# A change to a kernel

A Trainium2 kernel in Tile for eight cores. Each change is traced through the code before it is run; then its result is given, and at the end why.

## The inputs

From the reference program:

~~~python
D_MODEL = 1024
BATCH = 1
SEQ = 512
DEPTH = 1
CHUNK = 64
MIX_A_WIDTH = D_MODEL // 2
MIX_B_WIDTH = D_MODEL - MIX_A_WIDTH
A_GROUPS = 8
A_GROUP_DIM = MIX_A_WIDTH // A_GROUPS
A_BLOCK = 128
B_HEADS = 8
B_HEAD_DIM = MIX_B_WIDTH // B_HEADS
B_LEFT_CHUNKS = 8
B_BAND = (B_LEFT_CHUNKS + 1) * CHUNK
REL_CLIP = 128
PEER_HEADS = 8
PEER_NKEYS = 128
PEER_EXPERTS = PEER_NKEYS * PEER_NKEYS
PEER_QDIM = 256
PEER_HALF = PEER_QDIM // 2
PEER_TOPK = 16
PEER_TOKEN_BLOCK = 128
IN_COLS = 2 * MIX_A_WIDTH + 3 * MIX_B_WIDTH
EPS = 1e-6
NEG_INF = -1e30
kernel_name = "hybrid_gmlp_chunkattn_peer_block"
_drawn_inputs = setup_float32
def setup_float32(seed: int = 0) -> dict:
    key = jax.random.key(0)
    ks = jax.random.split(key, 16)
    f32 = jnp.float32
    nrm = lambda k, shape, sc: jax.random.normal(k, shape, f32) * sc
    return {
        "x": nrm(ks[0], (BATCH, SEQ, D_MODEL), 1.0),
        "ln_mix_g": 1.0 + nrm(ks[1], (DEPTH, D_MODEL), 0.02),
        "w_in": nrm(ks[2], (DEPTH, D_MODEL, IN_COLS), D_MODEL ** -0.5),
        "gmlp_norm_g": 1.0 + nrm(ks[3], (DEPTH, MIX_A_WIDTH), 0.02),
        "gmlp_w_s": nrm(ks[4], (DEPTH, A_GROUPS, A_BLOCK, A_BLOCK), A_BLOCK ** -0.5),
        "gmlp_b_s": 1.0 + nrm(ks[5], (DEPTH, A_GROUPS, A_BLOCK), 0.1),
        "q_norm_g": 1.0 + nrm(ks[6], (DEPTH, B_HEAD_DIM), 0.02),
        "k_norm_g": 1.0 + nrm(ks[7], (DEPTH, B_HEAD_DIM), 0.02),
        "rel_bias": nrm(ks[8], (DEPTH, B_HEADS, 2 * REL_CLIP + 1), 0.1),
        "w_out": nrm(ks[9], (DEPTH, D_MODEL, D_MODEL), D_MODEL ** -0.5),
        "ln_ffn_g": 1.0 + nrm(ks[10], (DEPTH, D_MODEL), 0.02),
        "peer_w_query": nrm(ks[11], (DEPTH, D_MODEL, PEER_HEADS * PEER_QDIM), D_MODEL ** -0.5),
        "peer_sub_keys": nrm(ks[12], (DEPTH, PEER_HEADS, 2, PEER_NKEYS, PEER_HALF), PEER_HALF ** -0.5),
        "peer_u": nrm(ks[13], (DEPTH, PEER_EXPERTS, D_MODEL), D_MODEL ** -0.5),
        "peer_v": nrm(ks[14], (DEPTH, PEER_EXPERTS, D_MODEL), 0.1),
    }
def setup_float32(seed=0):
    import zlib
    import numpy as np
    out = dict(_drawn_inputs(seed))
    spreads = {}
    factors = {'ln_mix_g': 3.742,
     'gmlp_norm_g': 23.152,
     'q_norm_g': 8.0,
     'k_norm_g': 8.0,
     'rel_bias': 23.138,
     'ln_ffn_g': 64.0,
     'gmlp_b_s': 3.573}
    for name, (base, spread) in spreads.items():
        noise = np.random.default_rng([zlib.crc32(name.encode()), seed]).standard_normal(out[name].shape)
        drawn = base * np.exp(spread * noise) if base else spread * noise
        out[name] = __import__('jax').numpy.asarray(drawn.astype(out[name].dtype))
    for name, factor in factors.items():
        out[name] = (out[name] * factor).astype(out[name].dtype)
    return out
def setup_inputs():
    return {k: jnp.asarray(v).astype(jnp.bfloat16) for k, v in setup_float32(0).items()}
~~~

## The kernel

This version passes the check below.

~~~python
import collections
import contextlib
import concourse.bass as bass
from concourse import mybir
F32 = mybir.dt.float32
BF = mybir.dt.bfloat16
FR = mybir.dt.float32r
FH = mybir.dt.float16
U32 = mybir.dt.uint32
I32 = mybir.dt.int32
AF = mybir.ActivationFunctionType
ALU = mybir.AluOpType
AX = mybir.AxisListType
ET = mybir.EngineType
GROUPS = [list(range(8))]
EPS = 1e-6
NT = 3
NEG = -1e30
STARTS = [0, 16, 24, 29, 33, 36, 38, 40] + list(range(42, 50))
COUNTS = [16, 8, 5, 4, 3, 2, 2, 2]
def input_shard_spec():
    c = ("core_a", "core_b", "hbm")
    return {
        "gmlp_norm_g": (None, c),
        "gmlp_w_s": (None, c, None, None),
        "gmlp_b_s": (None, c, None),
        "rel_bias": (None, c, None),
        "peer_w_query": (None, None, c),
        "peer_sub_keys": (None, c, None, None, None),
        "peer_u": (None, c, None),
        "peer_v": (None, c, None),
    }
def kernel(tc, ins, outs):
    with tc.manual_schedule(engines={ET.PE, ET.Activation, ET.DVE, ET.SP}):
        _body(tc, ins, outs)
def _body(tc, ins, outs):
    nc = tc.nc
    V, S, P, T, Y = nc.vector, nc.scalar, nc.gpsimd, nc.tensor, nc.sync
    def exchange(out, in_, stream, behind=(), **kw):
        block = nc.cur_bb.bb.instructions
        n = len(block)
        with tc.collective(replica_groups=GROUPS, shared_outs=[out], sems=1, stream=stream) as cc:
            (sem,) = cc.sems
            inc = cc.remote_dma_broadcast_einops(out, in_, remote_sem=sem, **kw)
            cc.wait_inc(sem, inc, acquire=[out])
        for first in behind:
            after(first, next(i for i in block[n:] if i.engine == ET.Pool), "ahead of the exchange on its engine")
        return block[-1]
    def inst(i):
        return i if isinstance(i, mybir.Instruction) else i.ins
    def after(first, then, reason):
        tc.add_manual_dep(inst(then), inst(first).name, mybir.DependencyInfo(mybir.DependencyClass.Sync, mybir.DependencyReason.DATA), reason=reason)
    with contextlib.ExitStack() as st:
        sb = st.enter_context(tc.tile_pool(name="sb", bufs=1))
        tk = st.enter_context(tc.tile_pool(name="tk", bufs=1))
        ps = st.enter_context(tc.tile_pool(name="ps", bufs=1, space=bass.MemoryType.PSUM))
        dr = st.enter_context(tc.tile_pool(name="dr", bufs=1, space=bass.MemoryType.DRAM))
        def psA(shape, dt, name):
            return ps.tile(shape, dt, name=name, tag="A", bufs=2)
        def psB(shape, dt, name):
            return ps.tile(shape, dt, name=name, tag="B", bufs=2)
        def psC(shape, dt, name):
            return ps.tile(shape, dt, name=name, tag="C", bufs=2)
        def psU(shape, dt, name):
            return ps.tile(shape, dt, name=name, tag="U", bufs=2)
        early = contextlib.ExitStack()
        er = early.enter_context(tc.tile_pool(name="early", bufs=1))
        first = contextlib.ExitStack()
        fr = first.enter_context(tc.tile_pool(name="first", bufs=1, side="right"))
        fill = collections.deque()
        def F(engines):
            for e in engines:
                if fill:
                    fill.popleft()(e)
        pid = S.partition_id()
        idb = sb.tile([128, 128], BF, name="idb")
        P.memset(idb[:], 1.0)
        P.affine_select(out=idb[:], in_=idb[:], pattern=[[-1, 128]], compare_op=ALU.is_equal, fill=0.0, base=0, channel_multiplier=1)
        flip = er.tile([128, 128], BF, name="flip")
        P.memset(flip[:], 1.0)
        P.affine_select(out=flip[:], in_=flip[:], pattern=[[1, 128]], compare_op=ALU.is_equal, fill=0.0, base=-127, channel_multiplier=1)
        vecs = sb.tile([32, 128], BF, name="vecs")
        V.memset(vecs[:], 0.0)
        x = [er.tile([128, 1024], BF, name="xin", tag="big", bufs=8) for _ in range(4)]
        def load_x(a):
            Y.dma_start(out=x[a][:], in_=ins["x"][0][128 * a:128 * a + 128, :])
        win = fr.tile([128, 8, 5, 64], BF, name="win")
        def load_w(eng, index, j):
            eng.dma_start(
                out=win[:, :, j, :],
                in_=ins["w_in"][0][:, bass.ds(index * 64 + 512 * j, 64)].rearrange("(k p) c -> p k c", p=128),
            )
        for j in (2, 3, 4):
            load_w(S, pid, j)
        rb = er.tile([1, 257], BF, name="rb")
        load_x(0)
        Y.dma_start(out=rb[:], in_=ins["rel_bias"][0])
        load_x(1)
        dum = sb.tile([1, 8], F32, name="dum")
        V.memset(dum[:], 0.0)
        S.activation(out=dum[:, 0:1], in_=dum[:, 1:2], func=AF.Gelu_apprx_tanh)
        pidy = Y.partition_id()
        load_w(Y, pidy, 0)
        load_w(Y, pidy, 1)
        ones = sb.tile([32, 128], F32, name="ones")
        V.memset(ones[:], 1.0)
        eps = sb.tile([128, 1], F32, name="eps")
        V.memset(eps[:], EPS)
        onesb = sb.tile([128, 128], BF, name="onesb")
        V.memset(onesb[:], 1.0)
        pw = sb.tile([128, 8], F32, name="pw")
        V.memset(pw[:], -0.5)
        idz = sb.tile([32, 32], BF, name="idz")
        V.tensor_copy(idz[:], idb[0:32, 0:32])
        cst = sb.tile([128, 2, 16], BF, name="cst")
        for j in range(16):
            V.memset(cst[:, 0, j:j + 1], float(STARTS[j]))
            V.memset(cst[:, 1, j:j + 1], float(STARTS[j] - (STARTS[j - 1] if j else 0)))
        sel = sb.tile([128, 3, 16], BF, name="sel")
        V.memset(sel[:], 0.0)
        with nc.allow_low_precision(reason="sum of one-hots"):
            V.tensor_reduce(out=sel[:, 1, :], in_=idb[:].rearrange("p (r t) -> p t r", t=16), axis=AX.X, op=ALU.add)
        erow = er.tile([1, 640], BF, name="erow")
        V.memset(erow[:, 639:640], 0.0)
        V.tensor_copy(erow[:, 0:383], rb[:, 256:257].to_broadcast([1, 383]))
        rev = bass.AP(rb[:].tensor, rb[:, 256:257].offset, [list(rb[:].ap[0]), [-1, 256]])
        V.tensor_copy(erow[:, 383:639], rev)
        escr = dr.tile([1, 640], BF, name="escr")
        Y.dma_start(out=escr[:], in_=erow[:])
        load_x(2)
        load_x(3)
        wsr = er.tile([128, 128], BF, name="wsr")
        Y.dma_start(out=wsr[:], in_=ins["gmlp_w_s"][0, 0])
        sk = er.tile([128, 2, 128], BF, name="sk")
        gvb = er.tile([128, 64], BF, name="gvb")
        Y.dma_start(out=gvb[:], in_=ins["gmlp_norm_g"][0].partition_broadcast(128))
        UT = sb.tile([128, 16, 8, 128], BF, name="UT")
        for i in range(NT):
            Y.dma_start_transpose(out=UT[:, i], in_=ins["peer_u"][0][128 * i:128 * i + 128, :])
            if i == 0:
                biasr = er.tile([128, 512], BF, name="biasr")
                eap = escr[:]
                bias_in = Y.dma_start(out=biasr[:], in_=bass.AP(eap.tensor, eap.offset, [[1, 128], [1, 512]]))
        P.dma_start(out=vecs[0:8, :], in_=ins["ln_mix_g"][0].rearrange("(k p) -> k p", p=128))
        P.dma_start(out=vecs[17:18, 0:64], in_=ins["q_norm_g"][0:1, :])
        P.dma_start(out=vecs[18:19, 0:64], in_=ins["k_norm_g"][0:1, :])
        P.dma_start(out=vecs[8:16, :], in_=ins["ln_ffn_g"][0].rearrange("(k p) -> k p", p=128))
        P.dma_start(out=vecs[16:17, :], in_=ins["gmlp_b_s"][0])
        idf = sb.tile([128, 128], F32, name="idf")
        P.tensor_copy(idf[:], idb[:])
        idr = sb.tile([128, 128], FR, name="idr")
        P.tensor_copy(idr[:], idf[:])
        warm = psA([128, 8, 128], BF, "warm")
        def dummy(n):
            for i in range(n):
                T.transpose(warm[:, i % 8, :], idb[:], idb[:])
        dummy(18)
        def warmup(n):
            w = psU([128, 8, 128], BF, "u_p")
            for i in range(n):
                T.transpose(w[:, i % 8, :], idb[:], idb[:])
        gcol = sb.tile([128, 32], F32, name="gcol")
        def rsqrt_mean(out, ss, n):
            V.tensor_scalar(out=out, in0=ss, scalar1=1.0 / n, scalar2=EPS, op0=ALU.mult, op1=ALU.add)
            return P.tensor_tensor(out=out, in0=out, in1=pw[0:out.shape[0], 0:out.free_size()], op=ALU.pow)
        wp = fr.tile([128, 8, 5, 64], FR, name="wp")
        for j in (2, 3, 4):
            P.tensor_copy(wp[:, :, j, :], win[:, :, j, :])
        def cast_w(j):
            S.activation(out=wp[:, :, j, :], in_=win[:, :, j, :], func=AF.Copy)
        ssx = er.tile([128, 4], F32, name="ssx")
        rx = er.tile([128, 4], F32, name="rx")
        junk = er.tile([128, 1024], BF, name="junk")
        uvg = er.tile([128, 4, 2, 64], F32, name="uvg")
        qkv = er.tile([128, 4, 3, 64], F32, name="qkv")
        va = er.tile([128, 4, 64], BF, name="va")
        ssv = [er.tile([128, 2], F32, name=f"ssv{h}") for h in range(2)]
        ssvr = [er.tile([128, 8, 2], F32, name=f"ssvr{h}") for h in range(2)]
        xT = [fr.tile([128, 8, 256], FR, name=f"xT{h}") for h in range(2)]
        xts = {}
        def transpose_x(a):
            xts[a] = psB([128, 8, 128], BF, "xt_p")
            for k in range(8):
                T.transpose(xts[a][:, k, :], x[a][:, 128 * k:128 * k + 128], idb[:])
        def evac_x(a, k0=0, k1=8):
            h, j = a // 2, a % 2
            V.tensor_tensor(out=xT[h][:, k0:k1, 128 * j:128 * j + 128], in0=xts[a][:, k0:k1, :], in1=gcol[:, k0:k1].unsqueeze(2).to_broadcast([128, k1 - k0, 128]), op=ALU.mult)
        def evac_x_act(a):
            h, j = a // 2, a % 2
            for k in range(8):
                S.activation(out=xT[h][:, k, 128 * j:128 * j + 128], in_=xts[a][:, k, :], func=AF.Copy, scale=gcol[:, k:k + 1])
        def square_x(a):
            S.activation(out=junk[:], in_=x[a][:], func=AF.Square, accum_out=ssx[:, a:a + 1])
        pps = {}
        def project_part(a, pool, name, j0, j1):
            h, j = a // 2, a % 2
            pp = pool([128, 512], F32, name)
            for k in range(8):
                T.matmul(pp[:, 0:64 * (j1 - j0)], lhsT=xT[h][:, k, 128 * j:128 * j + 128], rhs=wp[:, k, j0:j1, :].rearrange("p j c -> p (j c)"), start=(k == 0), stop=(k == 7))
            return pp
        def project_qkv(a):
            pps[a, 1] = project_part(a, psU, "qkv_p", 2, 5)[:, 0:192]
        def project_uv(a):
            pps[a, 0] = project_part(a, psA, "uv_p", 0, 2)[:, 0:128]
        def project(a):
            pp = project_part(a, psA, "proj_p", 0, 5)
            pps[a, 0], pps[a, 1] = pp[:, 0:128], pp[:, 128:320]
        def proj_act(a):
            h, j = a // 2, a % 2
            S.activation(out=uvg[:, a, :, :].rearrange("p j c -> p (j c)"), in_=pps[a, 0], func=AF.Gelu_apprx_tanh, scale=rx[:, a:a + 1])
            S.activation(out=junk[:, 0:64], in_=uvg[:, a, 1, :], func=AF.Square, accum_out=ssv[h][:, j:j + 1])
        def proj_dve(a):
            V.tensor_scalar(out=qkv[:, a, :, :].rearrange("p j c -> p (j c)"), in0=pps[a, 1], scalar1=rx[:, a:a + 1], scalar2=None, op0=ALU.mult)
        gqk = er.tile([64, 1], F32, name="gqk")
        gm1 = er.tile([128, 1], F32, name="gm1")
        gm2 = er.tile([1, 1], F32, name="gm2")
        wT = er.tile([128, 128], FR, name="wT")
        kyT = er.tile([128, 2, 128], FR, name="kyT")
        gmax = sb.tile([128, 1], F32, name="gmax")
        gsc = er.tile([128, 8], F32, name="gsc")
        ginv = er.tile([128, 1], F32, name="ginv")
        cps = {}
        def consts_a():
            gcol2_p = psC([128, 32], BF, "gcol2_p")
            T.transpose(gcol2_p[:], vecs[:], idb[0:32, 0:32])
            V.tensor_copy(gcol[:, 8:32], gcol2_p[:, 8:32])
            V.tensor_tensor(out=gqk[:], in0=gcol[0:64, 17:18], in1=gcol[0:64, 18:19], op=ALU.mult)
            V.tensor_reduce(out=gm1[:], in_=gcol[:, 8:16], axis=AX.X, op=ALU.max, apply_absolute_value=True)
        def consts_w():
            wt_p = psC([128, 128], BF, "wt_p")
            T.transpose(wt_p[:], wsr[:], idb[:])
            V.tensor_copy(wT[:], wt_p[:])
            V.memset(wT[64:128, 0:64].bitcast(F32), 0.0)
        def consts_b():
            gm_p = psC([1, 128], F32, "gm_p")
            T.transpose(gm_p[:], gm1[:], idf[:])
            V.tensor_reduce(out=gm2[:], in_=gm_p[:], axis=AX.X, op=ALU.max)
        def consts_d():
            sk_p = psC([128, 2, 128], BF, "sk_p")
            T.transpose(sk_p[:, 0, :], sk[:, 0, :], idb[:])
            T.transpose(sk_p[:, 1, :], sk[:, 1, :], idb[:])
            V.tensor_copy(kyT[:], sk_p[:])
        def consts_c():
            gmx_p = psC([128, 1], F32, "gmx_p")
            T.matmul(gmx_p[:], lhsT=ones[0:1, :], rhs=gm2[:], start=True, stop=True)
            V.tensor_scalar(out=gmax[:], in0=gmx_p[:], scalar1=1e-30, scalar2=None, op0=ALU.max)
            V.reciprocal(ginv[:], gmax[:])
            V.tensor_scalar(out=gsc[:], in0=gcol[:, 8:16], scalar1=ginv[:], scalar2=None, op0=ALU.mult)
        xo = []
        def load_small():
            Y.dma_start(out=sk[:], in_=ins["peer_sub_keys"][0, 0].rearrange("h k d -> k h d"))
            for h in range(2):
                xh = er.tile([32, 1024], BF, name=f"xo{h}")
                for j in range(2):
                    Y.dma_start(out=xh[16 * j:16 * j + 16, :], in_=ins["x"][0][bass.ds(pidy * 16 + 128 * (2 * h + j), 16), :])
                xo.append(xh)
        wo = er.tile([128, 8, 1024], BF, name="wo")
        wq = er.tile([128, 8, 256], BF, name="wq")
        def load_wo(pieces, then=None):
            for i, hf in pieces:
                d = Y.dma_start(
                    out=wo[64 * hf:64 * hf + 64, 4 * i:4 * i + 4, :],
                    in_=ins["w_out"][0][512 * hf + 256 * i:512 * hf + 256 * i + 256, :].rearrange("(r p) d -> p r d", p=64),
                )
                if then is not None:
                    after(then, d, "the exchange goes first")
        def load_wq(then):
            d = Y.dma_start(out=wq[:], in_=ins["peer_w_query"][0].rearrange("(k p) c -> p k c", p=128))
            after(then, d, "the exchange goes first")
        U = []
        def load_u(n, then=None):
            for _ in range(min(n, 16 - NT - len(U))):
                i = NT + len(U)
                ui = er.tile([128, 1024], BF, name="ui", tag="big", bufs=8)
                d = Y.dma_start(out=ui[:], in_=ins["peer_u"][0][128 * i:128 * i + 128, :])
                if then is not None:
                    after(then, d, "the exchange goes first")
                U.append(ui)
        def ut(i):
            def f(eng):
                u_p = psU([128, 8, 128], BF, "u_p")
                for k in range(8):
                    T.transpose(u_p[:, k, :], U[i - NT][:, 128 * k:128 * k + 128], idb[:])
                if eng == "v":
                    V.tensor_copy(UT[:, i], u_p[:])
                else:
                    S.activation(out=UT[:, i], in_=u_p[:], func=AF.Copy)
            return f
        for i in range(NT, 16):
            fill.append(ut(i))
        kT = er.tile([64, 512], FR, name="kT")
        rq, kn, qT, qkps = {}, {}, {}, {}
        pows = []
        kTs = []
        def norm_a(h):
            t0, t1 = 2 * h, 2 * h + 2
            sq = er.tile([128, 2, 2, 64], F32, name="sq", bufs=2)
            V.tensor_tensor(out=sq[:], in0=qkv[:, t0:t1, 0:2, :], in1=qkv[:, t0:t1, 0:2, :], op=ALU.mult)
            r = er.tile([128, 2, 2], F32, name="rqk", bufs=2)
            V.tensor_reduce(out=r[:].rearrange("p j a -> p a j"), in_=sq[:], axis=AX.X, op=ALU.add)
            V.tensor_scalar(out=r[:], in0=r[:], scalar1=1.0 / 64.0, scalar2=EPS, op0=ALU.mult, op1=ALU.add)
            for j in (1, 0):
                pows.append(P.tensor_tensor(out=r[:, j, :], in0=r[:, j, :], in1=pw[:, 0:2], op=ALU.pow))
            rq[h] = r
            qk_p = (psB if h else psC)([64, 2, 256], F32, "qk_p")
            for j in range(2):
                T.transpose(qk_p[:, 0, 128 * j:128 * j + 128], qkv[:, t0 + j, 0, :], idf[:])
            qkps[h] = qk_p
        def norm_q(h):
            q = er.tile([64, 256], FR, name="qT", bufs=2)
            V.tensor_scalar(out=q[:], in0=qkps[h][:, 0, :], scalar1=gqk[:], scalar2=0.125, op0=ALU.mult, op1=ALU.mult)
            qT[h] = q
        def norm_v(h):
            V.tensor_copy(va[:, 2 * h:2 * h + 2], qkv[:, 2 * h:2 * h + 2, 2, :])
        def norm_b(h):
            t0, t1 = 2 * h, 2 * h + 2
            kn[h] = kk = er.tile([128, 2, 64], F32, name="kn", bufs=2)
            V.tensor_tensor(out=kk[:], in0=qkv[:, t0:t1, 1, :], in1=rq[h][:, 1, :].unsqueeze(2).to_broadcast([128, 2, 64]), op=ALU.mult)
        def norm_c(h):
            kk = kn[h]
            for j in range(2):
                T.transpose(qkps[h][:, 1, 128 * j:128 * j + 128], kk[:, j, :], idf[:])
            kTs.append(S.activation(out=kT[:, 256 * h:256 * h + 256], in_=qkps[h][:, 1, :], func=AF.Copy))
        mix = [er.tile([128, 2, 128], F32, name=f"mix{h}") for h in range(2)]
        sps, prs, dens, maxes = {}, {}, {}, []
        def att_s(a):
            h, j = a // 2, a % 2
            n = 128 * (a + 1)
            s_p = psA([128, 512], F32, "s_p")
            T.matmul(s_p[:, 0:n], lhsT=qT[h][:, 128 * j:128 * j + 128], rhs=kT[:, 0:n], start=True, stop=True)
            sps[a] = s_p
        def att_max(a):
            h, j = a // 2, a % 2
            n = 128 * (a + 1)
            ss = er.tile([128, 512], F32, name="ss", bufs=2)
            V.scalar_tensor_tensor(out=ss[:, 0:n], in0=sps[a][:, 0:n], scalar=rq[h][:, 0, j:j + 1], in1=bias[:, 512 - n:512], op0=ALU.mult, op1=ALU.add)
            nmx = er.tile([128, 1], F32, name="nmx", bufs=2)
            den = er.tile([128, 1], F32, name="den", bufs=2)
            maxes.append(V.tensor_reduce(out=nmx[:], in_=ss[:, 0:n], axis=AX.X, op=ALU.max, negate=True))
            pr = er.tile([128, 512], BF, name="pr", bufs=2)
            S.activation(out=pr[:, 0:n], in_=ss[:, 0:n], func=AF.Exp, bias=nmx[:], accum_out=den[:])
            prs[a], dens[a] = pr, den
        def att_t(a):
            pT_p = (psB if h else psC)([128, 4, 128], BF, "pT_p")
            for i in range(a + 1):
                T.transpose(pT_p[:, i, :], prs[a][:, 128 * i:128 * i + 128], idb[:])
            pT = er.tile([128, 4, 128], BF, name="pT", bufs=2)
            V.tensor_copy(pT[:, 0:a + 1, :], pT_p[:, 0:a + 1, :])
            rden = er.tile([128, 1], F32, name="rden", bufs=2)
            V.reciprocal(rden[:], dens[a][:])
            prs[a], dens[a] = pT, rden
        def att_o(a):
            h, j = a // 2, a % 2
            o_p = psC([128, 64], F32, "o_p")
            for i in range(a + 1):
                T.matmul(o_p[:], lhsT=prs[a][:, i, :], rhs=va[:, i, :], start=(i == 0), stop=(i == a))
            V.tensor_scalar(out=mix[h][:, j, 64:128], in0=o_p[:], scalar1=dens[a][:], scalar2=None, op0=ALU.mult)
        rvs, vns, vgs = {}, {}, {}
        def gate_g(h):
            vg = er.tile([128, 2, 64], F32, name="vg", bufs=1)
            V.tensor_tensor(out=vg[:], in0=uvg[:, 2 * h:2 * h + 2, 1, :], in1=gvb[:].unsqueeze(1).to_broadcast([128, 2, 64]), op=ALU.mult)
            vgs[h] = vg
        def gate_a(h):
            rv = er.tile([128, 2], F32, name="rv", bufs=2)
            V.tensor_reduce(out=rv[:], in_=ssvr[h][:].rearrange("p r f -> p f r"), axis=AX.X, op=ALU.add)
            rsqrt_mean(rv[:], rv[:], 512.0)
            rvs[h] = rv
        def gate_b(h):
            vn = er.tile([128, 2, 64], FR, name="vn", bufs=2)
            V.tensor_tensor(out=vn[:], in0=vgs[h][:], in1=rvs[h][:].unsqueeze(2).to_broadcast([128, 2, 64]), op=ALU.mult)
            vns[h] = vn
        def gate_c(h):
            t0, t1 = 2 * h, 2 * h + 2
            vn = vns[h]
            sp_p = psC([128, 2, 64], F32, "sp_p")
            T.matmul(sp_p[:].rearrange("p a c -> p (a c)"), lhsT=wT[:], rhs=vn[:].rearrange("p a c -> p (a c)"), start=True, stop=True)
            V.scalar_tensor_tensor(out=mix[h][:, :, 0:64], in0=sp_p[:], scalar=gcol[:, 16:17], in1=uvg[:, t0:t1, 0, :], op0=ALU.add, op1=ALU.mult)
        mR = {}
        mixdone = []
        got_m = []
        def mix_t(h):
            m_p = (psB if h else psC)([128, 2, 128], F32, "m_p")
            for j in range(2):
                T.transpose(m_p[:, j, :], mix[h][:, j, :], idf[:])
            mT = er.tile([128, 8, 2, 2, 16], BF, name=f"mT{h}")
            m_v = m_p[:].rearrange("p a (s t) -> p s a t", t=16)
            V.tensor_copy(mT[:, :, 0], m_v)
            mixdone.append(V.tensor_tensor(out=mT[:, :, 1], in0=m_v, in1=mT[:, :, 0], op=ALU.subtract))
            m = er.tile([128, 8, 64], BF, name=f"mR{h}")
            got_m.append(exchange(m[:], mT[:].rearrange("p s h a t -> p s (h a t)"), "m", rearrange="R p S f -> S p R f", behind=(pows[1],)))
            mR[h] = m
        got_x = {}
        x1ps = {}
        x1n = {}
        x1T, xa, xgs, r1s, sqs = {}, {}, {}, {}, {}
        def x1_rest(h):
            x1_e(h)
            G(1)
            F("s")
            yield
            x1_b(h)
            yield
            F("s")
            G(1)
            x1_c(h)
            yield
        def x1_a(h):
            x1_p = psC([128, 8, 32], F32, "x1_p")
            for r in range(-1, 8):
                for k in range(8):
                    if r < 0:
                        T.matmul(x1_p[:, k, :], lhsT=xo[h][:, 128 * k:128 * k + 128], rhs=idz[:], start=(k == 0), stop=False)
                        continue
                    for part in range(2):
                        m = T.matmul(x1_p[:, k, :], lhsT=wo[:, r, 128 * k:128 * k + 128], rhs=mR[h][:, r, 32 * part:32 * part + 32], start=False, stop=(r == 7 and k == 7 and part == 1))
            x1ps[h] = x1_p
        def x1_e(h):
            x1_p = x1ps[h]
            sqx = er.tile([128, 8, 32], BF, name="sqx", bufs=2)
            S.activation(out=sqx[:], in_=x1_p[:], func=AF.Square)
            xg = er.tile([128, 8, 32], F32, name="xg", bufs=1)
            V.tensor_tensor(out=xg[:], in0=x1_p[:], in1=gsc[:].unsqueeze(2).to_broadcast([128, 8, 32]), op=ALU.mult)
            x1 = er.tile([128, 8, 32], FR, name=f"x1T{h}")
            S.activation(out=x1[:], in_=x1_p[:], func=AF.Copy)
            x1T[h] = x1
            xgs[h], sqs[h] = xg, sqx
        def x1_n(h):
            x1n[h] = sb.tile([32, 1024], F32, name=f"x1n{h}")
            for dh in range(2):
                n_p = psC([32, 512], F32, "n_p")
                for k in range(4):
                    T.matmul(n_p[:, 128 * k:128 * k + 128], lhsT=x1T[h][:, 4 * dh + k, :], rhs=idr[:], start=True, stop=True)
                S.activation(out=x1n[h][:, 512 * dh:512 * dh + 512], in_=n_p[:], func=AF.Copy)
        def x1_bc0():
            ss_p = psC([128, 32], F32, "ss_p")
            for k in range(8):
                T.matmul(ss_p[:], lhsT=onesb[:], rhs=sqs[0][:, k, :], start=(k == 0), stop=(k == 7))
            r1 = er.tile([128, 32], F32, name="r1b")
            S.activation(out=r1[:], in_=ss_p[:], func=AF.Sqrt, scale=1.0 / 1024.0, bias=eps[:])
            V.reciprocal(r1[:], r1[:])
            xb = er.tile([128, 8, 32], FH, name="xb0")
            xah = sb.tile([128, 8, 8, 32], FH, name="xa0")
            for i in range(2):
                k0, k1 = 4 * i, 4 * i + 4
                V.tensor_tensor(out=xb[:, k0:k1], in0=xgs[0][:, k0:k1], in1=r1[:].unsqueeze(1).to_broadcast([128, 4, 32]), op=ALU.mult)
                got_x[i] = exchange(xah[:, :, k0:k1, :].rearrange("p r k t -> p r (k t)"), xb[:, k0:k1].rearrange("p k t -> p (k t)"), "xX"[i], repeat="R p f -> S p R f", behind=(pows[1],))
            xa[0] = xah
        def x1_b(h):
            ssx_p = psC([32, 1], F32, "ssx_p")
            for k in range(8):
                T.matmul(ssx_p[:], lhsT=sqs[h][:, k, :], rhs=onesb[:, 0:1], start=(k == 0), stop=(k == 7))
            r1 = er.tile([32, 1], F32, name="r1", bufs=2)
            rsqrt_mean(r1[:], ssx_p[:], 1024.0)
            r1s[h] = r1
        def x1_c(h):
            dg = er.tile([32, 32], F32, name="dg", bufs=2)
            V.tensor_scalar(out=dg[:], in0=idf[0:32, 0:32], scalar1=r1s[h][:], scalar2=None, op0=ALU.mult)
            r1_p = psC([128, 32], F32, "r1_p")
            T.matmul(r1_p[:], lhsT=ones[:], rhs=dg[:], start=True, stop=True)
            xb = er.tile([128, 8, 32], FH, name=f"xb{h}")
            V.tensor_tensor(out=xb[:], in0=xgs[h][:], in1=r1_p[:].unsqueeze(1).to_broadcast([128, 8, 32]), op=ALU.mult)
            xah = sb.tile([128, 8, 8, 32], FH, name=f"xa{h}")
            exchange(xah[:].rearrange("p r k t -> p r (k t)"), xb[:].rearrange("p k t -> p (k t)"), "x", repeat="R p f -> S p R f", behind=(pows[1],))
            xa[h] = xah
        sc = {}
        qlast = []
        def query(h):
            qq_p = psA([128, 2, 256], F32, "qq_p")
            for k in range(8):
                for hf in range(2):
                    m = T.matmul(qq_p[:, hf, :], lhsT=wq[:, k, 128 * hf:128 * hf + 128], rhs=xa[h][:, :, k, :].rearrange("p r (a t) -> p a r t", a=2), start=(k == 0 and hf == 0), stop=(k == 7 and hf == 1))
            qq = er.tile([128, 2, 256], FR, name="qq", bufs=1)
            if h == 0:
                V.tensor_scalar(out=qq[:], in0=qq_p[:], scalar1=gmax[:], scalar2=None, op0=ALU.mult)
            else:
                S.activation(out=qq[:], in_=qq_p[:], func=AF.Copy, scale=gmax[:])
            return qq
        def scores(h, qq):
            sch = sb.tile([128, 2, 2, 128], F32, name=f"sc{h}")
            sc_p = psC([128, 2, 2, 128], F32, "sc_p")
            for j in range(2):
                for hf in range(2):
                    m = T.matmul(sc_p[:, j, hf, :], lhsT=qq[:, hf, 128 * j:128 * j + 128], rhs=kyT[:, hf, :], start=True, stop=True)
            S.activation(out=sch[:], in_=sc_p[:], func=AF.Copy)
            sc[h] = sch
            qlast.append(m)
        hT = [sb.tile([128, 16, 2, 128], BF, name=f"hT{h}") for h in range(2)]
        H = collections.deque()
        hp = [None]
        def h_unit(h, i):
            def f():
                if i % 2 == 0:
                    hp[0] = psA([128, 2, 256], F32, "h_p")
                for k in range(8):
                    T.matmul(hp[0][:, i % 2, :], lhsT=UT[:, i, k, :], rhs=xa[h][:, :, k, :].rearrange("p r (a t) -> p a r t", a=2), start=(k == 0), stop=(k == 7))
                if i % 2 == 1:
                    S.activation(out=hT[h][:, i - 1:i + 1].rearrange("p i a t -> p i (a t)"), in_=hp[0][:], func=AF.Gelu_apprx_tanh, scale=gmax[:])
            return f
        for h in range(2):
            for i in range(16):
                H.append((h, i, h_unit(h, i)))
        done_u = [16 - len(fill)]
        def G(n=1):
            for _ in range(min(n, len(H))):
                h, i, f = H.popleft()
                while fill and 16 - len(fill) <= i:
                    F("s")
                f()
        tks, sls = {}, {}
        def topk_a(h):
            v16 = tk.tile([128, 2, 2, 16], F32, name="v16", bufs=2)
            ix = tk.tile([128, 2, 16, 2], U32, name="ix", bufs=2)
            rows = [(a, hf) for a in range(2) for hf in range(2)]
            tmps = {}
            for step in range(5):
                for a, hf in rows:
                    row = sc[h][:, a, hf, :]
                    if step == 0:
                        V.max(v16[:, a, hf, 0:8], row)
                        yield
                    elif step == 1:
                        tmps[a, hf] = tk.tile([128, 128], F32, name="tmp", bufs=4)
                        V.match_replace(tmps[a, hf][:], v16[:, a, hf, 0:8], row, -3.0e38)
                        yield
                    elif step == 2:
                        V.max(v16[:, a, hf, 8:16], tmps[a, hf][:])
                        yield
                    elif step == 3:
                        V.max_index(ix[:, hf, 0:8, a], v16[:, a, hf, 0:8], row)
                        yield
                    else:
                        V.max_index(ix[:, hf, 8:16, a], v16[:, a, hf, 8:16], tmps[a, hf][:])
                        yield
            tks[h] = (v16, ix)
        def topk_b(h):
            v16, ix = tks[h]
            cand = tk.tile([128, 2, 50], F32, name="cand", bufs=2)
            for j, n in enumerate(COUNTS):
                V.tensor_tensor(out=cand[:, :, STARTS[j]:STARTS[j] + n], in0=v16[:, :, 1, 0:n], in1=v16[:, :, 0, j:j + 1].to_broadcast([128, 2, n]), op=ALU.add)
                yield
            V.tensor_tensor(out=cand[:, :, 42:50], in0=v16[:, :, 0, 8:16], in1=v16[:, :, 1, 0:1].to_broadcast([128, 2, 8]), op=ALU.add)
            yield
            best = tk.tile([128, 2, 16], F32, name="best", bufs=2)
            pos = tk.tile([128, 16, 2], U32, name="pos", bufs=2)
            tmp = tk.tile([128, 2, 50], F32, name="tmpc", bufs=2)
            for a in range(2):
                V.max(best[:, a, 0:8], cand[:, a, :])
                yield
            ixb = tk.tile([128, 2, 16, 2], BF, name="ixb", bufs=2)
            V.tensor_copy(ixb[:], ix[:])
            yield
            for a in range(2):
                V.match_replace(tmp[:, a, :], best[:, a, 0:8], cand[:, a, :], -3.0e38)
                yield
            di0 = tk.tile([128, 16, 2], BF, name="di0", bufs=2)
            V.tensor_copy(di0[:, 0:1, :], ixb[:, 0, 0:1, :])
            yield
            for a in range(2):
                V.max(best[:, a, 8:16], tmp[:, a, :])
                yield
            V.tensor_tensor(out=di0[:, 1:16, :], in0=ixb[:, 0, 1:16, :], in1=ixb[:, 0, 0:15, :], op=ALU.subtract)
            yield
            for a in range(2):
                V.max_index(pos[:, 0:8, a], best[:, a, 0:8], cand[:, a, :])
                yield
                V.max_index(pos[:, 8:16, a], best[:, a, 8:16], tmp[:, a, :])
                yield
            ee = tk.tile([128, 2, 16], F32, name="ee", bufs=2)
            V.tensor_tensor(out=ee[:], in0=best[:], in1=best[:, :, 0:1].to_broadcast([128, 2, 16]), op=ALU.subtract)
            yield
            tks[h] = (ixb, di0, pos, ee)
        def softmax_exp(h):
            ee = tks[h][3]
            S.activation(out=ee[:], in_=ee[:], func=AF.Tanh, scale=0.5)
        def topk_c(h):
            ixb, di0, pos, th = tks[h]
            ee = tk.tile([128, 2, 16], F32, name="ee2", bufs=2)
            V.tensor_scalar(out=ee[:], in0=th[:], scalar1=-1.0, scalar2=1.0, op0=ALU.mult, op1=ALU.add)
            yield
            V.reciprocal(ee[:], ee[:])
            yield
            V.scalar_tensor_tensor(out=ee[:], in0=th[:], scalar=1.0, in1=ee[:], op0=ALU.add, op1=ALU.mult)
            yield
            posb = tk.tile([128, 32], BF, name="posb", bufs=2)
            V.tensor_copy(posb[:], pos[:].rearrange("p k a -> p (k a)"))
            yield
            slot = tk.tile([128, 3, 2, 16], BF, name="slot", bufs=2)
            ge = tk.tile([128, 16, 32], BF, name="ge", bufs=1)
            V.tensor_tensor(out=ge[:], in0=posb[:].unsqueeze(1).to_broadcast([128, 16, 32]), in1=cs[:, 0], op=ALU.is_ge)
            yield
            m12 = tk.tile([128, 16, 2, 32], BF, name="m12", bufs=1)
            V.tensor_tensor(out=m12[:, :, 1, :], in0=ge[:], in1=cs[:, 1], op=ALU.mult)
            yield
            V.tensor_tensor(out=m12[:, :, 0, :].rearrange("p j (k a) -> p j k a", a=2), in0=ge[:].rearrange("p j (k a) -> p j k a", a=2), in1=di0[:].unsqueeze(2).to_broadcast([128, 16, 16, 2]), op=ALU.mult)
            yield
            for w in (8, 4, 2, 1):
                V.tensor_tensor(out=m12[:, 0:w], in0=m12[:, 0:w], in1=m12[:, w:2 * w], op=ALU.add)
                yield
            k2 = tk.tile([128, 32], BF, name="k2", bufs=2)
            V.tensor_tensor(out=k2[:], in0=posb[:], in1=m12[:, 0, 1], op=ALU.subtract)
            yield
            V.tensor_copy(slot[:, 0].rearrange("p a k -> p k a"), m12[:, 0, 0].rearrange("p (k a) -> p k a", a=2))
            yield
            m3 = tk.tile([128, 16, 32], BF, name="m3", bufs=1)
            m3v = m3[:].rearrange("p j (k a) -> p j k a", a=2)
            V.tensor_tensor(out=m3v, in0=k2[:].rearrange("p (k a) -> p k a", a=2).unsqueeze(1).to_broadcast([128, 16, 16, 2]), in1=iot[:, 0:16, 0:2].unsqueeze(2).to_broadcast([128, 16, 16, 2]), op=ALU.is_equal)
            yield
            es = tk.tile([128, 2], F32, name="es", bufs=2)
            V.tensor_reduce(out=es[:], in_=ee[:], axis=AX.X, op=ALU.add)
            yield
            V.tensor_tensor(out=m3v, in0=m3v, in1=ixb[:, 1].unsqueeze(2).to_broadcast([128, 16, 16, 2]), op=ALU.mult)
            yield
            V.reciprocal(es[:], es[:])
            yield
            for w in (8, 4, 2, 1):
                V.tensor_tensor(out=m3[:, 0:w], in0=m3[:, 0:w], in1=m3[:, w:2 * w], op=ALU.add)
                yield
                if w == 8:
                    V.tensor_tensor(out=slot[:, 2], in0=ee[:], in1=es[:].unsqueeze(2).to_broadcast([128, 2, 16]), op=ALU.mult)
                    yield
            V.tensor_copy(slot[:, 1].rearrange("p a k -> p k a"), m3[:, 0].rearrange("p (k a) -> p k a", a=2))
            yield
            sls[h] = slot
        srecv = {}
        def slots(h):
            slot = sls[h]
            ssend = tk.tile([16, 3, 8, 2, 16], BF, name="ssend", bufs=1)
            sp = psB([16, 3, 2, 128], BF, "slot_p")
            for q in range(3):
                for a in range(2):
                    T.transpose(sp[:, q, a, :], slot[:, q, a, :], idb[:])
            for q in range(3):
                V.tensor_copy(ssend[:, q], sp[:, q].rearrange("p a (s t) -> p s a t", t=16))
            sr = tk.tile([128, 3, 32], BF, name=f"srecv{h}")
            got_s = exchange(sr[:], ssend[:].rearrange("k q s a t -> k q (s a t)"), "s", rearrange="R k q (S t) -> S (R k) q t", behind=(mixdone[0],))
            srecv[h] = sr
            return got_s
        wrs, cr = {}, {}
        def w_prep(h):
            i1 = tk.tile([128, 32], I32, name="i1", bufs=2)
            V.tensor_copy(i1[:], srecv[h][:, 0, :])
            yield
            lo = tk.tile([128, 32], I32, name="lo", bufs=2)
            V.tensor_scalar(out=lo[:], in0=i1[:], scalar1=15, scalar2=None, op0=ALU.bitwise_and)
            yield
            hi = tk.tile([128, 32], I32, name="hi", bufs=2)
            V.tensor_scalar(out=hi[:], in0=i1[:], scalar1=4, scalar2=None, op0=ALU.logical_shift_right)
            yield
            lohi = tk.tile([128, 2, 32], BF, name="lohi", bufs=2)
            V.tensor_copy(lohi[:, 0], lo[:])
            yield
            V.tensor_copy(lohi[:, 1], hi[:])
            yield
            Rr = tk.tile([128, 16, 4, 8], BF, name="Rr", bufs=1)
            V.tensor_tensor(out=Rr[:], in0=lohi[:, 0].rearrange("p (g t) -> p g t", t=8).unsqueeze(1).to_broadcast([128, 16, 4, 8]), in1=iot[:, 0:16, :].unsqueeze(2).to_broadcast([128, 16, 4, 8]), op=ALU.is_equal)
            yield
            Cg = tk.tile([128, 8, 4, 8], BF, name="Cg", bufs=1)
            V.tensor_tensor(out=Cg[:], in0=lohi[:, 1].rearrange("p (g t) -> p g t", t=8).unsqueeze(1).to_broadcast([128, 8, 4, 8]), in1=iot[:, 0:8, :].unsqueeze(2).to_broadcast([128, 8, 4, 8]), op=ALU.is_equal)
            yield
            V.tensor_tensor(out=Cg[:], in0=Cg[:], in1=srecv[h][:, 2, :].rearrange("p (g t) -> p g t", t=8).unsqueeze(1).to_broadcast([128, 8, 4, 8]), op=ALU.mult)
            yield
            cr[h] = (Cg, Rr)
        ws_t = {}
        ab = {}
        def w_onehots(h, g):
            Cg, Rr = cr[h]
            A = lt.tile([128, 8, 16, 8], BF, name="A", bufs=3)
            Bm = lt.tile([128, 128, 8], BF, name="Bm", bufs=3)
            V.tensor_tensor(out=Bm[:], in0=srecv[h][:, 1, 8 * g:8 * g + 8].unsqueeze(1).to_broadcast([128, 128, 8]), in1=iot[:], op=ALU.is_equal)
            yield
            V.tensor_tensor(out=A[:], in0=Cg[:, :, g, :].unsqueeze(2).to_broadcast([128, 8, 16, 8]), in1=Rr[:, :, g, :].unsqueeze(1).to_broadcast([128, 8, 16, 8]), op=ALU.mult)
            ab[h, g] = (A, Bm)
            yield
        def w_mm(h, g):
            a = 2 * h + g // 2
            if g % 2 == 0:
                ws_t[a] = lt.tile([128, 8, 16, 16], BF, name="ws", bufs=2)
                wrs[a] = lt.tile([128, 8, 16, 16], BF, name="wr", bufs=4)
            A, Bm = ab[h, g]
            Av = A[:].rearrange("p c r t -> p (c r) t")
            for hh in range(2):
                w_p = psB([128, 4, 128], F32, "w_p")
                for t in range(4):
                    T.matmul(w_p[:, t, :], lhsT=Bm[:, :, 4 * hh + t], rhs=Av[:, :, 4 * hh + t], start=True, stop=True)
                o = 8 * (g % 2) + 4 * hh
                S.activation(out=ws_t[a][:].rearrange("p c i t -> p (c i) t")[:, :, o:o + 4], in_=w_p[:].rearrange("p t i -> p i t"), func=AF.Copy)
            if g % 2 == 1:
                exchange(wrs[a][:].rearrange("p c i t -> p c (i t)"), ws_t[a][:].rearrange("p c i t -> p c (i t)"), "w", rearrange="R p S f -> S p R f")
        def weight(a):
            h, j = a // 2, a % 2
            for i4 in range(4):
                hv = hT[h][:, 4 * i4:4 * i4 + 4, j, :].rearrange("p i (r t) -> p i r t", t=16)
                V.tensor_tensor(out=hv, in0=hv, in1=wrs[a][:, :, 4 * i4:4 * i4 + 4, :].rearrange("p r i t -> p i r t"), op=ALU.mult)
                yield
        def weave(*gens):
            gens = list(gens)
            while gens:
                for g in list(gens):
                    if next(g, None) is None and g.gi_frame is None:
                        gens.remove(g)
        def chain(*gens):
            for g in gens:
                yield from g
        def v_block(a, c, n):
            h, j = a // 2, a % 2
            y_p = psA([128, 512], F32, "y_p")
            for i in range(16):
                T.matmul(y_p[:, 0:n], lhsT=hT[h][:, i, j, :], rhs=VV[:, i, c:c + n], start=(i == 0), stop=(i == 15))
            ys = lt.tile([128, 512], BF, name="ys", bufs=2)
            S.activation(out=ys[:, 0:n], in_=y_p[:, 0:n], func=AF.Copy)
            yr = lt.tile([128, 512], BF, name="yr", bufs=2)
            exchange(yr[:, 0:n], ys[:, 0:n], "y", rearrange="R (S t) f -> S (R t) f")
            return yr
        def finish(a, c, n, yr):
            h, j = a // 2, a % 2
            o_p = psC([32, 512], F32, "fin_p")
            T.matmul(o_p[:, 0:n], lhsT=sel[:, 1 - j:3 - j, :].rearrange("p z t -> p (z t)"), rhs=yr[:, 0:n], start=True, stop=True)
            ob = lt.tile([32, 512], BF, name="ob", bufs=2)
            V.tensor_tensor(out=ob[:, 0:n], in0=o_p[:, 0:n], in1=x1n[h][:, c:c + n], op=ALU.add)
            of = lt.tile([128, 512], BF, name="of", bufs=2)
            exchange(of[:, 0:n], ob[16 * j:16 * j + 16, 0:n], "o", repeat="R p f -> S (R p) f")
            Y.dma_start(out=outs[0][0][128 * a:128 * a + 128, c:c + n], in_=of[:, 0:n])
        prev = []
        blocks = [(a, 512 * dh, 512) for a in range(4) for dh in range(2)][:-1] + [(3, 512, 256), (3, 768, 256)]
        def v_blocks(count):
            for _ in range(min(count, len(blocks))):
                a, c, n = blocks.pop(0)
                yr = v_block(a, c, n)
                if prev:
                    finish(*prev.pop())
                prev.append((a, c, n, yr))
        transpose_x(0)
        gcol_p = psC([128, 8], BF, "gcol_p")
        T.transpose(gcol_p[:], vecs[0:8, :], idb[0:8, 0:8])
        V.tensor_copy(gcol[:, 0:8], gcol_p[:])
        evac_x(0)
        transpose_x(1)
        evac_x(1)
        square_x(0)
        square_x(1)
        cast_w(0)
        cast_w(1)
        rsqrt_mean(rx[:, 0:2], ssx[:, 0:2], 1024.0)
        square_x(2)
        dummy(28)
        project_qkv(0)
        project_qkv(1)
        proj_dve(0)
        proj_dve(1)
        consts_a()
        project_uv(0)
        project_uv(1)
        norm_a(0)
        transpose_x(2)
        proj_act(0)
        bias_p = psU([128, 512], F32, "bias_p")
        T.matmul(bias_p[:], lhsT=flip[:], rhs=biasr[:], start=True, stop=True)
        proj_act(1)
        bias = er.tile([128, 512], BF, name="bias")
        S.activation(out=bias[:], in_=bias_p[:], func=AF.Copy)
        transpose_x(3)
        load_wo([(0, 0)])
        load_small()
        got_n = exchange(ssvr[0][:], ssv[0][:], "n", repeat="R p f -> S p R f", behind=(pows[1],))
        norm_q(0)
        norm_b(0)
        norm_c(0)
        S.activation(out=dum[:, 2:3], in_=uvg[0:1, 1, 0, 0:1], func=AF.Exp)
        consts_w()
        norm_v(0)
        warmup(6)
        V.memset(bias[0:64, 448:512], NEG)
        att_s(0)
        att_s(1)
        warmup(16)
        att_max(0)
        load_wo([(0, 1), (1, 0), (1, 1)], kTs[0])
        att_max(1)
        gate_g(0)
        gate_a(0)
        att_t(0)
        warmup(7)
        evac_x(2, 0, 4)
        att_t(1)
        gate_b(0)
        att_o(0)
        att_o(1)
        warmup(6)
        gate_c(0)
        mix_t(0)
        load_wq(mixdone[0])
        load_u(4, mixdone[0])
        evac_x(2, 4, 8)
        consts_b()
        warmup(12)
        consts_c()
        project(2)
        warmup(6)
        x1_a(0)
        square_x(3)
        evac_x_act(3)
        S.activation(out=dum[:, 2:3], in_=dum[:, 6:7], func=AF.Sqrt)
        rsqrt_mean(rx[:, 2:4], ssx[:, 2:4], 1024.0)
        x1_e(0)
        x1_bc0()
        project(3)
        first.close()
        vp = st.enter_context(tc.tile_pool(name="vp", bufs=1, side="right", reuse_waits="tile"))
        proj_act(2)
        proj_dve(2)
        F("v")
        consts_d()
        proj_dve(3)
        norm_a(1)
        proj_act(3)
        S.activation(out=dum[:, 3:4], in_=uvg[0:1, 3, 0, 0:1], func=AF.Exp)
        got_n = exchange(ssvr[1][:], ssv[1][:], "n", repeat="R p f -> S p R f", behind=(pows[3], mixdone[0]))
        F("s")
        x1_n(0)
        warmup(6)
        qq0 = query(0)
        G(1)
        scores(0, qq0)
        norm_b(1)
        norm_q(1)
        norm_v(1)
        norm_c(1)
        F("v")
        att_s(2)
        att_s(3)
        G(1)
        load_u(4, got_x[1])
        att_max(2)
        gate_g(1)
        gate_a(1)
        att_max(3)
        S.activation(out=dum[:, 4:5], in_=dens[3][0:1, :], func=AF.Gelu_apprx_tanh)
        F("s")
        gate_b(1)
        att_t(2)
        att_t(3)
        G(1)
        gate_c(1)
        att_o(2)
        att_o(3)
        F("s")
        mix_t(1)
        load_u(16, got_m[1])
        weave(topk_a(0))
        G(1)
        F("s")
        G(1)
        VV = vp.tile([128, 16, 1024], BF, name="VV")
        vd = []
        def load_v():
            for i in range(16):
                d = Y.dma_start(out=VV[:, i, :], in_=ins["peer_v"][0][128 * i:128 * i + 128, :])
                after(got_s if i < 3 else vd[i - 3], d, "the slots come first, then three loads in flight")
                vd.append(d)
        io_i = sb.tile([128, 128], I32, name="io_i")
        late = P.iota(io_i[:], pattern=[[1, 128]], base=0, channel_multiplier=0)
        after(mixdone[1], late, "off the first part's way")
        iot = sb.tile([128, 128, 8], BF, name="iot")
        P.tensor_copy(iot[:], io_i[:].unsqueeze(2).to_broadcast([128, 128, 8]))
        cs = sb.tile([128, 2, 16, 32], BF, name="cs")
        late = P.tensor_copy(cs[:], cst[:].unsqueeze(3).to_broadcast([128, 2, 16, 32]))
        after(mixdone[1], late, "off the first part's way")
        F("s")
        def topk_bc(h):
            yield from topk_b(h)
            softmax_exp(h)
            yield from topk_c(h)
        x1_a(1)
        rest = topk_bc(0)
        for _ in range(10):
            next(rest)
        weave(x1_rest(1), rest)
        F("s")
        G(1)
        F("s")
        G(1)
        qq1 = query(1)
        G(1)
        scores(1, qq1)
        F("s")
        got_s = slots(0)
        x1_n(1)
        F("sss")
        load_v()
        early.close()
        lt = st.enter_context(tc.tile_pool(name="late", bufs=1, reuse_waits="tile"))
        top = topk_a(1)
        for _ in range(4):
            next(top)
        weave(top, chain(w_prep(0), *[w_onehots(0, g) for g in range(4)]))
        G(5)
        for g in range(4):
            w_mm(0, g)
            G(1)
        weave(topk_b(1))
        softmax_exp(1)
        weave(topk_c(1), weight(0))
        G(9)
        slots(1)
        v_blocks(1)
        weave(w_prep(1))
        for g in range(4):
            weave(w_onehots(1, g))
            w_mm(1, g)
            G(2 if g % 2 else 1)
        weave(weight(1))
        G(len(H))
        v_blocks(1)
        weave(weight(2))
        v_blocks(2)
        weave(weight(3))
        v_blocks(len(blocks))
        finish(*prev.pop())
~~~

## The check

Each version is built for the chip and then run in the instruction-level simulator with its race detector on. The run must end, and the outputs must be finite and agree with the reference within bounds. A version can fail by a data race, a semaphore race, a deadlock, NaN or inf, wrong values, a read of memory that it has not written, or a refusal by the build. The simulator fills memory that was never written with NaN and refuses most reads of bytes that still belong to an earlier tile. Tile gives a tile its slot at its first write; tiles of one tag take their slots in the order in which the code first writes them, while other ready work may be reordered; a deadlock over slots is found when the kernel is built.

## Change 1, to the kernel above

~~~diff
--- before.py
+++ after.py
@@ -190,7 +190,7 @@
             for k in range(8):
                 S.activation(out=xT[h][:, k, 128 * j:128 * j + 128], in_=xts[a][:, k, :], func=AF.Copy, scale=gcol[:, k:k + 1])
         def square_x(a):
-            S.activation(out=junk[:], in_=x[a][:], func=AF.Square, accum_out=ssx[:, a:a + 1])
+            return S.activation(out=junk[:], in_=x[a][:], func=AF.Square, accum_out=ssx[:, a:a + 1])
         pps = {}
         def project_part(a, pool, name, j0, j1):
             h, j = a // 2, a % 2
@@ -291,7 +291,7 @@
         kT = er.tile([64, 512], FR, name="kT")
         rq, kn, qT, qkps = {}, {}, {}, {}
         pows = []
-        kTs = []
+        kTs, pTs = [], []
         def norm_a(h):
             t0, t1 = 2 * h, 2 * h + 2
             sq = er.tile([128, 2, 2, 64], F32, name="sq", bufs=2)
@@ -341,11 +341,11 @@
             S.activation(out=pr[:, 0:n], in_=ss[:, 0:n], func=AF.Exp, bias=nmx[:], accum_out=den[:])
             prs[a], dens[a] = pr, den
         def att_t(a):
-            pT_p = (psB if h else psC)([128, 4, 128], BF, "pT_p")
+            pT_p = (psB if h else psU)([128, 4, 128], BF, "pT_p")
             for i in range(a + 1):
                 T.transpose(pT_p[:, i, :], prs[a][:, 128 * i:128 * i + 128], idb[:])
             pT = er.tile([128, 4, 128], BF, name="pT", bufs=2)
-            V.tensor_copy(pT[:, 0:a + 1, :], pT_p[:, 0:a + 1, :])
+            pTs.append(V.tensor_copy(pT[:, 0:a + 1, :], pT_p[:, 0:a + 1, :]))
             rden = er.tile([128, 1], F32, name="rden", bufs=2)
             V.reciprocal(rden[:], dens[a][:])
             prs[a], dens[a] = pT, rden
@@ -779,7 +779,6 @@
         gate_g(0)
         gate_a(0)
         att_t(0)
-        warmup(7)
         evac_x(2, 0, 4)
         att_t(1)
         gate_b(0)
@@ -792,12 +791,12 @@
         load_u(4, mixdone[0])
         evac_x(2, 4, 8)
         consts_b()
-        warmup(12)
+        warmup(18)
         consts_c()
         project(2)
         warmup(6)
         x1_a(0)
-        square_x(3)
+        after(pTs[1], square_x(3), "the attention goes first")
         evac_x_act(3)
         S.activation(out=dum[:, 2:3], in_=dum[:, 6:7], func=AF.Sqrt)
         rsqrt_mean(rx[:, 2:4], ssx[:, 2:4], 1024.0)
~~~

### Trace

1. The diff, hunk by hunk.
 - `square_x` now returns its `S.activation`; operands `junk`, `x[a]`, `ssx` are unchanged.
 - `kTs, pTs = [], []` adds a Python list of instructions.
 - `att_t`: the pool expression goes from `psB if h else psC` to `psB if h else psU`, and the copy `V.tensor_copy(pT..., pT_p...)` is appended to `pTs`. Tags B, C, U are touched, each `bufs=2`, one 2 KiB bank per tile.
 - `warmup(7)` after `att_t(0)` is removed: one tile of tag U fewer.
 - `warmup(12)` becomes `warmup(18)`: same tile, indices `i % 8`.
 - `square_x(3)` gets a Sync edge from `pTs[1]`: the ACT queue now waits on a DVE copy.

2. `square_x` returning a value. `after` calls `inst(then)`, which accepts an instruction or an object with `.ins`; `kTs` is already filled from the return of an `S.activation` and used in the same way by `load_wo(..., kTs[0])`. The other callers, `square_x(0)` to `square_x(2)`, ignore the result. This closes.

3. `pTs` indices. `pTs` is made before `att_t` is called. The calls in order are `att_t(0)`, `att_t(1)`, and later `att_t(2)`, `att_t(3)`. At `after(pTs[1], square_x(3), ...)` the list holds two entries, so `pTs[1]` is the copy of `att_t(1)`. No index error.

4. Which pool does `att_t` use? The function has parameter `a` only. Unlike `att_s`, `att_max` and `att_o`, it has no line `h, j = a // 2, a % 2`. So `h` is the enclosing variable of `_body`. The body binds it in `for h in range(2): for i in range(16): H.append((h, i, h_unit(h, i)))`, which runs before the main sequence and leaves `h == 1`. The comprehensions and the other functions have their own `h`. Hence `psB if h else psU` is `psB` for all four calls, before and after the change. The pool edit has no effect on slots: `pT_p` of blocks 0 and 1 lives in tag B.

5. Removed and lengthened warmups. `warmup(7)` has no reader, and its `u_p` tile serves nothing else. `warmup(18)` writes transposes at indices 0 to 7 repeatedly, in bank-sized `[128, 8, 128]` BF = 2048 bytes per partition, never read. Tag U around it has `bias_p`, earlier warmups, then `u_p` of the fills; each is released by accessors that precede the next use. Nothing is left waiting. This closes.

6. Tag B, first writes in code order: `xts[0]`, `xts[1]`, `xts[2]`, `xts[3]`, then `pT_p` of `att_t(0)`, `pT_p` of `att_t(1)`. `qk_p` and `m_p` for h=0 use their own parameter `h` and go to C, so they do not intervene. Two slots:
 - `xts[0]` is slot 0, freed after `evac_x(0)`; `xts[1]` is slot 1, freed after `evac_x(1)`.
 - `xts[2]` takes one slot and `xts[3]` the other.
 - `pT_p(0)` needs one of the two to be released.

7. Who releases `xts[2]`? Its readers are `evac_x(2, 0, 4)` and `evac_x(2, 4, 8)`, both on DVE. The second stands after `mix_t(0)`, therefore behind the `V.tensor_copy` of `att_t(0)` and of `att_t(1)` in DVE order. `tc.manual_schedule(engines={ET.PE, ET.Activation, ET.DVE, ET.SP})` names DVE, so its stream is taken in written order. `xts[2]` cannot be free before `pTs[0]` and `pTs[1]` have run.

8. Who releases `xts[3]`? Its only reader is `evac_x_act(3)`: eight `S.activation` with `in_=xts[a][:, k, :]` on ACT. How does the kernel before the change get past `att_t(0)`? The ACT stream after the two Exp of `att_max(0)` and `att_max(1)` is next `square_x(3)` and then `evac_x_act(3)`: `att_t`, `att_o`, `gate_a/b/c`, `mix_t(0)`, `consts_b`, `consts_c`, `project(2)` and `x1_a(0)` put nothing on ACT. `square_x(3)` reads `x[3]`, and `evac_x_act(3)` needs `xts[3]` and `gcol`; all are made earlier. So ACT runs ahead of the attention, frees the slot of `xts[3]`, and `pT_p(0)` takes it; `pT_p(1)` takes it again after `pTs[0]`. This is consistent with the kernel passing, and shows that progress rests on ACT being free to run ahead.

9. The new edge. `after(pTs[1], square_x(3), "the attention goes first")` makes `square_x(3)` wait for the DVE copy of `att_t(1)`. `tc.manual_schedule` names ET.Activation too, so what stands behind a waiting `square_x(3)` on ACT waits too. `evac_x_act(3)` stands directly behind it.

10. Does a cycle follow? Chain:
 - `square_x(3)` waits for `pTs[1]`, the copy of `att_t(1)`.
 - That copy is behind the copy of `att_t(0)` on DVE, and needs the transposes of `att_t(1)`, which are behind those of `att_t(0)` on PE.
 - The transposes of `att_t(0)` need a B slot: that of `xts[2]` or of `xts[3]`.
 - `xts[2]` is released by `evac_x(2, 4, 8)`, behind `pTs[1]` on DVE.
 - `xts[3]` is released by `evac_x_act(3)`, behind `square_x(3)` on ACT.
 Both branches return to the start. Neither slot can be freed, whichever one the allocator would choose.

11. Could another route break it? `evac_x(2, 0, 4)` alone leaves columns 4 to 8 unread, so it does not release the tile. Even it is behind the copy of `att_t(0)`. Pool and SP hold no reader of tag B here. Had `pT_p(0)` really gone to U, the edge would have been harmless, since U's warmup tiles free themselves on PE; step 4 rules that out. How the listed engines would behave if `manual_schedule` let them be reordered is not printed; with reordering, an early `evac_x_act(3)`, or both `evac_x(2, 0, 4)` and `evac_x(2, 4, 8)` early, would dissolve the cycle. The list, and the way the code interleaves engines line by line, point to written order.

12. Remaining places. Data ordering of `junk` and `ssx[:, 3:4]` is unchanged, as Tile tracks those accesses. No space changes. No operand is illegal.

13. Weighing: the pool edit is inert because `h` is the leftover 1, while the added edge blocks the only release that let the attention into tag B. The cycle does not depend on timing, and is over slots, so the build should report it before any simulation. The forecast is a deadlock; the residual doubt is whether the scheduler may reorder ACT or DVE.

Verdict before the run: it deadlocks (chance of passing: 5 in 100).

### Result

The version deadlocked.

~~~text
concourse.bass_interp.DeadlockException: Deadlock detected!
Tile pT_p_482 (needed by I-483, InstMatmult from kernel.py::346) is waiting for a slot of tag 'B' of pool 'ps' (bufs=2); all of that tag's slots are held by xt_p_378, xt_p_395.
If the tiles on a line above must be live at the same time, raise bufs= for their tag or give some of them another tag.
Core 0, ins I-485, InstTensorCopy from kernel.py::348 deadlocked waiting for instruction I-483, InstMatmult from kernel.py::346 to complete in instruction I-485
Core 0, ins I-487, InstReciprocal from kernel.py::350 deadlocked waiting for instruction I-485, InstTensorCopy from kernel.py::348 to start in instruction I-487
Core 0, ins I-488, InstTensorTensor from kernel.py::187 deadlocked waiting for instruction I-487, InstReciprocal from kernel.py::350 to start in instruction I-488
Core 0, ins I-490, InstMatmult from kernel.py::346 deadlocked waiting for instruction I-483, InstMatmult from kernel.py::346 to start in instruction I-490
Core 0, ins I-491, InstMatmult from kernel.py::346 deadlocked waiting for instruction I-483, InstMatmult from kernel.py::346 to start in instruction I-491
Core 0, ins I-493, InstTensorCopy from kernel.py::348 deadlocked waiting for instruction I-490, InstMatmult from kernel.py::346 to complete in instruction I-493
Core 0, ins I-493, InstTensorCopy from kernel.py::348 deadlocked waiting for instruction I-488, InstTensorTensor from /o
~~~

## Trying a fix

Steps 4 and 10 found this: `pT_p_482`, written by I-483 in `att_t(0)`, waits for tag 'B', whose slots `xt_p_378` and `xt_p_395` are `xts[2]` and `xts[3]`. The repair binds `h` in `att_t`, so that `psU` is really taken and the wait of `square_x(3)` stays.

~~~diff
--- before.py
+++ after.py
@@ -342,4 +342,5 @@
             prs[a], dens[a] = pr, den
         def att_t(a):
+            h = a // 2
             pT_p = (psB if h else psU)([128, 4, 128], BF, "pT_p")
             for i in range(a + 1):
~~~

Blocks 0 and 1 now take tag U, whose earlier tiles are `bias_p`, read on ACT before the Exp calls, and warmup tiles released by PE itself. The later `warmup(6)` and `warmup(18)` wait only for `pTs[0]` and `pTs[1]`, which need neither. Blocks 2 and 3 stay in B as before, and PSUM stays at eight banks. The remaining risk is an ordering fault hidden behind the deadlock. Chance of passing: 90 in 100.

The patched version passed the check.

The run confirms the cause: with `h` bound, blocks 0 and 1 take tag U and the edge to `square_x(3)` no longer closes a cycle; the patched version was not run on a chip. The patch cures the fault, gives up no hunk and adds no edge. The removed `warmup(7)` and the `warmup(18)` were not tested alone. "whose earlier tiles are `bias_p`" leaves out the two `qkv_p` tiles, read on DVE before the attention.

## Why change 1 failed

The rule that decides the case is the allocator's: a tile's slot returns only after its last accessor, so where `tc.manual_schedule` keeps an engine in written order, an edge that holds that engine also holds every release behind it.

Before the change `pT_p` was in B as well; ACT, not held for the `pT` copies, freed `xts[3]` there.

On a chip. The build stops while the instructions are being ordered, so no program exists and nothing reaches a chip.

The trace in hindsight. The forecast was right, by the true cause. Step 4 decided it by finding the leftover `h == 1`; steps 8 to 10 closed the cycle through ACT.

Step 11 left open whether the scheduler may reorder ACT or DVE. The result settles that no reordering broke the cycle: I-488, which is `evac_x(2, 0, 4)`, waits for I-487 to start, and I-487 waits for I-485. Step 11 also said that the edge would be harmless with `pT_p(0)` in U; the patched version keeps the edge, puts the tiles of blocks 0 and 1 in U, and passed.

To carry over. When a dependency is added that holds an engine until an instruction elsewhere, list which tile releases stand behind the held instruction, and check whether the awaited instruction, or anything that it waits for, needs one of those slots. When a pool choice hangs on a name such as `h`, find where that name is bound, in the function or around it, and which value it holds at the call, before believing the choice.
